# A change to a kernel

A Trainium2 kernel in raw Bass. Each change is traced through the code before it is run; then its result is given, and at the end why.

## The inputs

From the reference program:

~~~python
D_MODEL = 1024
BATCH = 1
SEQ = 512
DEPTH = 1
N_NSA_HEADS = 8
N_KV_HEADS = 2
GQA_GROUP = N_NSA_HEADS // N_KV_HEADS
HEAD_DIM = 64
NSA_WIDTH = N_NSA_HEADS * HEAD_DIM
KV_WIDTH = N_KV_HEADS * HEAD_DIM
N_BRANCHES = 3
N_GATES = N_BRANCHES * N_NSA_HEADS
CMP_BLOCK = 32
CMP_STRIDE = 16
CMP_HIDDEN = 4 * HEAD_DIM
SLC_BLOCK = 64
SLC_TOPK = 16
N_LOCAL_BLOCKS = 2
WINDOW = 512
Q_BLOCK = 128
GMLP_WIDTH = D_MODEL - NSA_WIDTH
N_GMLP_GROUPS = 8
GMLP_GROUP_DIM = GMLP_WIDTH // N_GMLP_GROUPS
GMLP_CHUNK = 128
IN_WIDTH = NSA_WIDTH + 6 * KV_WIDTH + N_GATES + 2 * GMLP_WIDTH
D_FF = ((8 * D_MODEL + 3 * 256 - 1) // (3 * 256)) * 256
N_BUCKETS = 32
REL_MAX_DISTANCE = 128
RMS_EPS = 1e-6
LN_EPS = 1e-5
gather_blocks = jax.vmap(jax.vmap(lambda blocks, ix: blocks[ix]))
D_MIX = D_MODEL
ATTN_WIDTH = D_MIX // 2
N_DIFF_HEADS = 4
DIFF_HEAD_DIM = ATTN_WIDTH // (2 * N_DIFF_HEADS)
DIFF_V_DIM = 2 * DIFF_HEAD_DIM
ATTN_QK = N_DIFF_HEADS * 2 * DIFF_HEAD_DIM
N_EXPERTS = 32
def setup_inputs(seed=0):
    out = dict(first_inputs(seed))
    for name, value in second_inputs(seed + 1).items():
        if name != "x":
            out[name + "_2"] = value
    return out
def setup_inputs(seed=0):
    import zlib
    import numpy as np
    out = dict(_drawn_inputs(seed))
    spreads = {}
    factors = {'cmp_pos_k': 4.787,
     'gmlp_ln_b': 3.734,
     'attn_norm_2': 2.93,
     'q_norm_2': 5.897,
     'k_norm_2': 7.842,
     'lam_q1_2': 3.865,
     'lam_k1_2': 3.141,
     'lam_q2_2': 3.204,
     'lam_k2_2': 5.561,
     'subln_2': 26.304,
     'pool_scale_2': 10.364,
     'b_router_2': 19.168,
     'b_gate_2': 37.183,
     'b_up_2': 54.084,
     'b_down_2': 35.724,
     'ple_gate_norm_2': 34.588,
     'ple_post_norm_2': 36.929,
     'ffn_norm_2': 7.449}
    for name, (base, spread) in spreads.items():
        noise = np.random.default_rng([zlib.crc32(name.encode()), seed]).standard_normal(out[name].shape)
        drawn = base * np.exp(spread * noise) if base else spread * noise
        out[name] = jnp.asarray(drawn.astype(out[name].dtype))
    for name, factor in factors.items():
        out[name] = (out[name] * factor).astype(out[name].dtype)
    return out
~~~

## The kernel

This version passes the check below. Parts that the changes do not touch are left out, as marked.

~~~python
import math
from contextlib import ExitStack
import numpy as np
import concourse.bass as bass
from concourse import mybir
F32 = mybir.dt.float32
F32R = mybir.dt.float32r
BF16 = mybir.dt.bfloat16
I32 = mybir.dt.int32
U32 = mybir.dt.uint32
ALU = mybir.AluOpType
ACT = mybir.ActivationFunctionType
AX = mybir.AxisListType
NEG = -1e30
EPS = 1e-6
# ... lines 16 to 22 left out
DOWN_ROWS = ((0, 4), (4, 4), (8, 3))
DOWN_PRODUCTS = (("A11", 0, 0), ("S2", None, 3), ("A12", 1, 0), ("S3", None, 1), ("S1", None, 0), ("A22", None, 2), ("S4", 1, 512))
DOWN_STEPS = [(p, r) for p in range(7) for r in range(3)]
DOWN_BANKS = (4, 6, 0, 2, 4, 6, 0)
DOWN_BUFS = [0, 2, 1, 3] * 4 + [2, 3, 0, 1, 0]
DOWN_SUMS = [(n, r) for r in range(3) for n in ("S1", "S2")] + [(n, r) for n in ("S3", "S4") for r in range(3)]
SUM_ROWS = ((0, 2), (2, 2), (4, 2), (6, 2), (8, 2), (10, 1))
class Count:
    def __init__(self, sem):
        self.sem, self.n = sem, 0
    def up(self, k=1):
        self.n += k
        return k
# ... lines 36 to 40 left out
    def __init__(self, src, k0, nk, cols, nout, raw=False, gain=None):
        self.src, self.k0, self.nk, self.cols = src, k0, nk, cols
# ... lines 43 to 45 left out
def front_chunks():
    out = []
    def columns(src, cols, nout, nk=8, gain=None):
        for k0 in range(0, nk, 4):
            out.append(Chunk(src, k0, 4, cols, nout, gain=gain))
    def both(src, rows):
        for k0, nk in rows:
# ... lines 53 to 66 left out
        for k0, nk in DOWN_ROWS:
# ... lines 68 to 74 left out
    loaded, last, outs, split, at, users = [0] * 6, [None] * 6, 0, 0, 0, []
    for c, ch in enumerate(out):
        ch.slot = OWN_SLOT[c] if c in OWN_SLOT else (c - sum(q < c for q in OWN_SLOT)) % 3
        ch.old = last[ch.slot]
        last[ch.slot] = c
        loaded[ch.slot] += 16
        ch.loaded = loaded[ch.slot]
        ch.first_out = outs
        outs += ch.nout
        ch.done = outs
        ch.at, at = at, at + (0 if ch.src == "sums" else 128 * ch.nk * ch.w)
        ch.split = None
# ... lines 87 to 102 left out
def program(nc, A):
    ctx = ExitStack()
    with ctx:
# ... lines 106 to 108 left out
        def s(name):
            if name not in sems:
                sems[name] = ctx.enter_context(nc.semaphore(name))
            return sems[name]
        SLOT = 2048
        NS = 6
        RING = sb("RING", [128, NS, SLOT])
        WH = sb("WH", [128, 3, SLOT], F32R)
        WL = sb("WL", [128, 3, SLOT], F32R)
        RA = sb("RA", [128, 8192], F32R)
        X = sb("X", [128, 4, 1024])
        CST = sb("CST", [128, 384])
        IDT, TRIU = CST[:, 0:128], CST[:, 128:256]
# ... lines 122 to 129 left out
        PS = [ctx.enter_context(nc.psum_tensor(f"PS{i}", [128, 512], F32)) for i in range(8)]
# ... lines 131 to 134 left out
        CH = front_chunks()
        SPLIT = {ch.split: ch for ch in CH if not ch.raw}
        def ar(off, n, p0=0, p1=128):
            assert off + n <= NAR, (off + n, NAR)
            return AR[p0:p1, off:off + n]
# ... lines 140 to 143 left out
        SSP = SMALL[:, 20:28]
        SSN = SMALL[:, 28:32]
        MX4, RX4 = SMALL[:, 268:272], SMALL[:, 272:276]
        XP = (RA[:, 0:4096].rearrange("p (k n) -> p k n", k=8), RA[:, 4096:8192].rearrange("p (k n) -> p k n", k=8))
        HID4 = [tuple(v[:, 4 * (z % 2):4 * (z % 2) + 4, 256 * (z // 2):256 * (z // 2) + 256] for v in XP) for z in range(4)]
        AT = {}
# ... lines 150 to 162 left out
        v_c = Count(s("v_chain"))
# ... lines 164 to 182 left out
        def act_split(e, j):
            if j not in SPLIT:
                return
            ch = SPLIT[j]
            n = ch.nk * ch.w
            e.wait_ge(s(f"w_ld{ch.slot}"), ch.loaded)
            if ch.after is not None:
                e.wait_ge(s("p_pr"), ch.after)
            if ch.gain is None:
                x = e.activation(WH[:, ch.buf, 0:n], RING[:, ch.slot, 0:n], ACT.Copy)
            else:
                for k in range(ch.nk):
                    v = slice(ch.w * k, ch.w * k + ch.w)
                    g = ch.gain + ch.k0 + k
                    x = e.activation(WH[:, ch.buf, v], RING[:, ch.slot, v], ACT.Copy, scale=GT[:, g:g + 1])
            x.then_inc(s("w_hi"), 1)
# ... lines 199 to 238 left out
        def split_of(c):
            if CH[c].buf is None:
                return tuple(v[:, 4:8, :] for v in XP)
            return tuple(W[:, CH[c].buf, :].rearrange("p (k n) -> p k n", k=4) for W in (WH, WL))
        def pe_tile(e, c, i, bank, start, stop):
            w = split_of(c)
            for k in range(4):
                x = pe_mm3(e, PS[bank][:, :], tuple(v[:, CH[c].k0 + k, i * 128:i * 128 + 128] for v in XP), tuple(v[:, k, :] for v in w),
                           start and k == 0, stop and k == 3)
            x.then_inc(s("p_pr"), 1)
# ... lines 249 to 254 left out
        XT = {"mix": 0, "mid": 8, "ffn": 16, "mix2": 24, "pool": 32, "qk": 36, "mx": 44, "emb": 48, "gate": 50}
# ... lines 256 to 258 left out
            e.tensor_scalar(M4, src, scale, eps, ALU.mult, ALU.add).then_inc(s("v_m4"), 1)
# ... lines 260 to 263 left out
        def act_put(e, n, j, src, scale=None):
# ... lines 265 to 269 left out
        def dve_put(e, n, j, src, scale=None):
            e.wait_ge(s("a_xt"), n + 1)
            if scale is None:
                e.tensor_tensor(XP[1][:, j, :], src, XP[0][:, j, :].bitcast(F32), ALU.subtract).then_inc(s("v_xt"), 1)
# ... lines 274 to 350 left out
                e.tensor_scalar(M4[:, i:i + 1], M4[:, i:i + 1], EPS, None, ALU.add).then_inc(s("v_m4"), 1)
                dve_out_gain(e, p, c, 1, i, GROW)
            def add(i):
                e.wait_ge(s("g_r4"), jpow(p, "P", i))
                e.wait_ge(v_c.sem, v_c.n)
                e.scalar_tensor_tensor(X[:, i, :], JJ[i], R4[:, i:i + 1], X[:, i, :], ALU.mult, ALU.add).then_inc(s("v_x"), 2)
            def mean(i):
                e.wait_ge(s("a_ss"), 4 * (p + 1) + i + 1)
                e.tensor_scalar(MX4[:, i:i + 1], SSN[:, i:i + 1], 1.0 / 1024, EPS, ALU.mult, ALU.add).then_inc(s("v_m4"), 1)
# ... lines 360 to 415 left out
        MA = RING[:, NS - 3, :].rearrange("p (i n) -> p i n", i=4)
# ... lines 417 to 439 left out
        NM = ATS[:, 64:66]
# ... lines 441 to 446 left out
        def act_start(e):
# ... lines 448 to 457 left out
            for i in range(4):
# ... lines 459 to 461 left out
                e.activation(WK[:, (i % 2) * 1024:(i % 2) * 1024 + 1024], X[:, i, :], ACT.Square,
                             accum_out=SSN[:, i:i + 1]).then_inc(s("a_ss"), 1)
# ... lines 464 to 520 left out
                e.tensor_scalar(M4[:, i:i + 1], SSN[:, i:i + 1], 1.0 / 1024, EPS, ALU.mult, ALU.add).then_inc(s("v_m4"), 1)
# ... lines 522 to 563 left out
        def pe_win(e):
# ... lines 565 to 589 left out
            for n in range(2):
                e.wait_ge(s("v_win"), AT["v_blk"] + 4 * n + 4)
                for c in (6 + 2 * n, 7 + 2 * n):
                    e.wait_ge(s(f"w_ld{CH[c].slot}"), CH[c].loaded)
                    for m in range(2):
                        if c % 2 == 0:
                            e.wait_ge(*((s("a_win"), AT["a_q"] + 1 + 2 * n + m), (s("a_win"), AT["a_kw"] + 1))[n * m])
                        for k in range(8):
                            k0 = 8 * (c % 2) + k
# ... lines 599 to 782 left out
        def dve_cmp_logits(e, i):
            z = i % 2
            lg = LG[z][:, 0:256].rearrange("p (h c) -> p h c", h=8)
            mx = stat(1, z)
# ... lines 787 to 867 left out
        S_B, T_B, O_B = (0, 1), (2, 3), (6, 7)
        def out_part(m, share):
            q = m % share
            return PS[O_B[m // share % 2]][:, 128 * q:128 * q + 128]
# ... lines 872 to 905 left out
        def act_attention(e, u0, units, sum_of, NM, LG, PX, PT, between):
            N = len(units)
            for n in range(N + 3):
# ... lines 909 to 916 left out
                if n < N:
# ... lines 918 to 921 left out
                    e.activation(PX[z][:, 0:w], LG[z][:, 0:w], ACT.Exp, bias=NM[:, z:z + 1], scale=-1.0,
                                 accum_out=sum_of(n)).then_inc(s("a_ex"), 1)
                between(e, n)
        def dve_attention(e, u0, units, bias_of, finish, NM, LG, between, steps, finished):
            for n in range(steps):
                z = n % 2
                if n < len(units):
# ... lines 929 to 932 left out
                    e.tensor_tensor_reduce(out=LG[z][:, 0:w], in0=PS[S_B[z]][:, 0:w], in1=bias_of(units[n])[:, 512 - w:512],
                                           scale=-1.0, scalar=3e38, op0=ALU.add, op1=ALU.min, accum_out=NM[:, z:z + 1]
# ... lines 935 to 940 left out
        NSA = [(i, h, br) for g in range(2) for h in range(4 * g, 4 * g + 4) for pair in ((3, 0), (2, 1)) for br in range(2) for i in pair]
        SECOND = [("q", 4), ("k", 4), ("k", 5), ("k", 6), ("k", 7), ("q", 5), ("q", 6), ("q", 7)]
# ... lines 943 to 957 left out
        def nsa_finish(e, m, u):
# ... lines 959 to 961 left out
            dst = MA[:, i, h * 64:(h + 1) * 64]
# ... lines 963 to 973 left out
            e.scalar_tensor_tensor(dst, ps[:, 64 * g:64 * g + 64], RI[:, c:c + 1], dst, ALU.mult, ALU.add).then_inc(s("v_fin"), 1)
# ... lines 975 to 999 left out
        def pe_nsa(e):
            e.wait_ge(s("v_qs"), 4)
            e.wait_ge(s("v_ks"), 4)
            first = {0: [("v_cl", 7)], 1: [("v_cl", 8)], 2: [("a_cp", 4)], 3: [("v_co", 4)], 6: [("a_win", AT["a_v"] + 3)],
                     7: [("a_win", AT["a_v"] + 4)]}
            pe_attention(e, 0, NSA, nsa_logits, nsa_values, PX, PT, first, pe_nsa_between, share=4)
        def act_nsa_between(e, n):
            if n < 16 and n % 2 == 0:
                kind, m = SECOND[n // 2]
# ... lines 1009 to 1031 left out
        def dve_nsa_between(e, n):
            if n < 16 and n % 2 == 1:
                kind, m = SECOND[n // 2]
# ... lines 1035 to 1177 left out
        def pe_down(e, st):
# ... lines 1179 to 1182 left out
            for half in range(2):
                bank = DOWN_BANKS[p] + half
# ... lines 1185 to 1209 left out
        def dve_hidden_sum(e, n):
            name, r = DOWN_SUMS[n]
            k0, nk = DOWN_ROWS[r]
# ... lines 1213 to 1228 left out
        def dve_weight_sums(e, n):
            k0, nk = SUM_ROWS[n]
# ... lines 1231 to 1249 left out
        def act_hidden(e, st):
            p, r = DOWN_STEPS[st]
            k0, nk = DOWN_ROWS[r]
# ... lines 1253 to 1255 left out
        def dve_hidden(e, st):
            p, r = DOWN_STEPS[st]
            k0, nk = DOWN_ROWS[r]
            hi, lo = (v[:, 0:nk, :] for v in HID4[DOWN_BUFS[st]])
# ... lines 1260 to 1273 left out
        def act_late_squares(e, part):
            (half, i0), sem, v = (((0, 0), "v_c11", 0), ((1, 2), "v_cc", 0), ((0, 2), "v_cc", 2), ((1, 0), "v_cc", 4))[part]
            for i in (i0, i0 + 1):
                e.wait_ge(s(sem), v + i - i0 + 1)
                e.wait_ge(s("a_sp"), 8 + 2 * part + i - i0)
                e.activation(JSW, JJ[i][:, 512 * half:512 * half + 512], ACT.Square,
                             accum_out=SSP[:, 4 * half + i:4 * half + i + 1]).then_inc(s("a_sp"), 1)
# ... lines 1281 to 1290 left out
            e.tensor_scalar(M4[:, i:i + 1], M4[:, i:i + 1], EPS, None, ALU.add).then_inc(s("v_m4"), 1)
# ... lines 1292 to 1300 left out
            e.scalar_tensor_tensor(X[:, i, :], JJ[i], R4[:, i:i + 1], X[:, i, :], ALU.mult, ALU.add).then_inc(s("v_x"), 2)
# ... lines 1302 to 1304 left out
            e.tensor_scalar(MX4[:, i:i + 1], SSN[:, i:i + 1], 1.0 / 1024, EPS, ALU.mult, ALU.add).then_inc(s("v_m4"), 1)
# ... lines 1306 to 1423 left out
        Z = cols(o, 4, 2048); o += 8192
        WB = ar(o, 3072); o += 3072
        DIAG3 = cols(o, 4, 128); o += 512
        AT2 = ar(o, 512); o += 512
        SUB = RING[:, NS - 2, 768:896]
        QKN = RING[:, NS - 2, 896:1024]
        MF = RING[:, NS - 2, 0:512]
        BAND = RING[:, NS - 1, 0:1536].rearrange("p (g a n) -> p g a n", g=4, a=3)
        LAMV = RING[:, NS - 2, 512:768]
        WPL = RING[:, NS - 2, 1024:1536].rearrange("p (g d) -> p g d", g=4)
        POSI = IDX[:, 0:4]
        LM = AT2[:, 0:8]
        J64 = AT2[:, 64:128]
        PF = AT2[:, 8:12]
        ANG = AT2[:, 128:160].rearrange("p (i f) -> p i f", i=4)
        KR = AT2[:, 160:192].rearrange("p (i f) -> p i f", i=4)
        COS = AT2[:, 192:224].rearrange("p (i f) -> p i f", i=4)
        SIN = AT2[:, 224:256].rearrange("p (i f) -> p i f", i=4)
        SQ = AT2[:, 256:320].rearrange("p (i a) -> p i a", i=4)
        SR = AT2[:, 320:384].rearrange("p (i a) -> p i a", i=4)
        FRQ = CST[:, 256:264]
        MAGIC = 12582912.0
        JK = (WB[:, 1024:2048], Z[:, 3, 1024:2048])
# ... lines 1447 to 1457 stand in the diff
        LAM_INIT = 0.8 - 0.6 * math.exp(-0.3 * 0)
        YP = tuple(W[:, 2, :].rearrange("p (k n) -> p k n", k=4) for W in (WH, WL))
        B3 = ar(13568, 1536).bitcast(BF16)
        BB = B3[:, 0:512]
        BRAW = [Z[:, w, 1024:2048] for w in range(3)]
        BRR, BHI = Z[:, 3, 1024:2048], ar(12288, 512).bitcast(BF16)
        def pe_mix2(e):
            XT4 = [X[:, i, :] for i in range(4)]
            for c, i in ((61, 2), (61, 3), (62, 2), (62, 3), (61, 0), (61, 1), (62, 0), (62, 1)):
                e.wait_ge(s("w_lo"), CH[c].split + 1)
                e.wait_ge(s("v_xt"), XT["mix2"] + 2 * LATE.index(i) + 2)
                pe_tile(e, c, i, H0[i], c == 61, c == 62)
# ... lines 1470 to 1472 left out
            pe_project(e, 63, full(H1), XP, 0, 8, {}, {})
            pe_project(e, 64, full(H1), XP, 4, 8, {}, {})
            free = {0: [("a_z", 2)], 1: [("v_z", 2)], 2: [("a_z", 1)], 3: [("v_z", 1)]}
            pe_project(e, 65, full(H0), XP, 0, 8, free, {})
            pe_project(e, 66, full(H0), XP, 4, 8, {}, {})
            free = {4: ("a_z", 3), 5: ("v_z", 3), 6: ("a_z", 4), 7: ("v_z", 4)}
            e.wait_ge(s("w_lo"), CH[67].split + 1)
            for i in range(4):
                e.wait_ge(s(free[4 + i][0]), free[4 + i][1])
                pe_tile(e, 67, i, H1[i], True, False)
# ... lines 1483 to 1486 left out
            e.wait_ge(s("w_lo"), CH[68].split + 1)
# ... lines 1488 to 1541 left out
        def act_mix2(e):
# ... lines 1543 to 1573 left out
            def v_out(c, i):
                bank, col = ((H0[i], 1536), (H1[i], 1024))[c == 68]
# ... lines 1576 to 1617 left out
        def dve_expert_bias(e, w):
            raw, dst = BRAW[w], B3[:, w * 1024:(w + 1) * 1024]
# ... lines 1620 to 1637 left out
        def dve_mix2(e):
# ... lines 1639 to 1671 left out
            for grp in range(2):
# ... lines 1673 to 1677 left out
                for i in ((3, 1), (1, 3))[grp]:
                    e.wait_ge(s("p_pr"), CH[62 + 2 * grp].first_out + (i + 1 if grp else (3, 4, -1, 0)[i]))
                    e.wait_ge(s("g_r4"), jpow(1, "X", i))
                    e.tensor_scalar(Z[:, i, grp * 512:(grp + 1) * 512], PS[(H0, H1)[grp][i]][:, :], RX4[:, i:i + 1], None, ALU.mult
                                    ).then_inc(s("v_z"), 1)
            for i in range(4):
                e.wait_ge(s("a_sq"), i + 1)
                e.tensor_reduce(SQ[:, i, :], JK[i % 2].rearrange("p (a d) -> p a d", d=64), AX.X, ALU.add).then_inc(s("v_sq"), 1)
            e.wait_ge(s("v_sq"), 4)
            e.tensor_scalar(SR, SQ, 1.0 / 64, EPS, ALU.mult, ALU.add).then_inc(s("v_few"), 1)
            e.wait_ge(s("a_few"), AT["a_sr"] + 1)
            e.reciprocal(SR, SR).then_inc(v_c.sem, v_c.up())
# ... lines 1690 to 1710 left out
        DIFF = [(i, h, c) for i in range(4) for h in range(4) for c in range(2)]
        UD = len(NSA)
        def diff_logits(e, pair, ps):
            i, h = pair[0][0:2]
            if i == 0:
                e.wait_ge(s("v_xt"), XT["qk"] + (4 if h == 0 else 2 * h + 2))
            k = slice(0, 128 * (i + 1))
            for n, (a, b) in enumerate(((0, 0), (0, 1), (1, 0))):
                for c in range(2):
                    r = slice(64 * c, 64 * c + 64)
                    x = e.matmul(ps[c][:, k], XP[a][r, h, i * 128:(i + 1) * 128], XP[b][r, 4 + h, k], start=(n == 0), stop=(n == 2))
                    if n == 2:
# ... lines 1723 to 1732 stand in the diff
            z, w = n % 2, diff_width(n // 2)
            e.wait_ge(s("p_s"), UD + n + 1)
            if n >= 2:
                e.wait_ge(s("a_ex"), UD + n - 1)
# ... lines 1737 to 1776 stand in the diff
            e.wait_ge(s("v_mx"), i + 1)
            if i < 3:
                pe_use_free(e, "t", i)
# ... lines 1780 to 1787 stand in the diff
                    e.wait_ge(s("w_lo"), CH[69 + half].split + 1)
                    pe_use_free(e, "f", g)
                a, b = ((0, 0), (0, 1), (1, 0))[part]
                x = e.matmul(PS[use_bank("f", g)][:, :], YP[a][:, k, i * 128:i * 128 + 128], split_of(69 + half)[b][:, k, :],
# ... lines 1792 to 1799 stand in the diff
            first_free.update({b: [("v_xt", XT["qk"] + QK_BANKS.index(b, 6) + 1)] for b in (2, 3)})
            for p in range(19):
                if p < 16:
                    if p:
                        e.wait_ge(s("v_lg"), UD + 2 * p)
                    else:
                        for b in S_B:
# ... lines 1807 to 1814 stand in the diff
                    if q >= 2:
                        e.wait_ge(s("a_pt"), UD + q - 1)
                    else:
# ... lines 1818 to 1870 stand in the diff
                    w = diff_width(q)
                    e.wait_ge(s("p_t"), UD + q + 1)
# ... lines 1873 to 1933 stand in the diff
                e.tensor_tensor(SOR[:, 4 * i:4 * i + 4], SO[:, 4 * i:4 * i + 4], NEGH, ALU.pow).then_inc(s("g_r4"), 1)
        o = 0
        EMB = cols(o, 4, 1024); o_emb = o; o += 4096
# ... lines 1937 to 2004 left out
        def vx(i, h):
            return VX_O + LAST.index((i, h)) + 1
        def sp_route(e):
            e.wait_ge(s("v_x"), VX_F)
# ... lines 2009 to 2015 left out
            for n, c in ((1, 70), (2, 71), (0, 72)):
                e.wait_ge(s("w_lo"), CH[c].split + 1)
                sp_expert_load(e, n, n, 0)
            e.wait_ge(s("v_mx"), 4)
# ... lines 2020 to 2028 left out
            for i in range(4):
                e.wait_ge(s("v_x"), vx(i, 1))
                e.dma_start(acc_d[i * 128:(i + 1) * 128, :], X[:, i, :]).then_inc(s("d_acc"), 16)
                e.wait_ge(s("a_xs"), i + 1)
                e.dma_start(xs_d[i * 128:(i + 1) * 128, :], XS[i]).then_inc(s("d_xs"), 16)
# ... lines 2034 to 2048 stand in the diff
                if n == 0:
                    e.wait_ge(s("a_pt"), UD + 15)
                elif n < 5:
                    e.wait_ge(s("a_rx"), n)
                elif n == 7:
                    e.wait_ge(s("a_rx"), 5)
                for j in range(4):
                    x = e.transpose(PS[ROWS_BANK[n]][:, j * 128:(j + 1) * 128], X[:, i, (4 * half + j) * 128:(4 * half + j + 1) * 128], IDT)
                x.then_inc(s("p_rx"), 1)
            def logits(i, js=range(8)):
                e.wait_ge(s("a_rx"), 2 * i + 1 + js[-1] // 4)
                if i == 0:
                    e.wait_ge(s("a_pt"), UD + 16)
                    e.wait_ge(s("v_wr"), 1)
                elif i < 3:
# ... lines 2064 to 2074 left out
                                 start=(j == 0), stop=(j == i))
                x.then_inc(s("p_be"), 1)
            def list_first(i):
                e.wait_ge(s("v_pa"), i + 1)
# ... lines 2079 to 2089 stand in the diff
            logits(0)
            rows_T(1, 0)
            product(2, 1)
            rows_T(1, 1)
            before(0)
            product(3, 0)
            logits(1)
            rows_T(2, 0)
            rows_T(2, 1)
            rows_T(3, 0)
            logits(2)
            before(1)
            product(3, 1)
# ... lines 2103 to 2106 left out
            rows_T(3, 1)
# ... lines 2108 to 2141 left out
        def act_route(e):
# ... lines 2143 to 2147 left out
            def squares(i):
                e.wait_ge(s("v_x"), vx(i, 1))
                if i:
                    e.wait_ge(s("a_ss"), 12 + i)
                if i < 3:
                    e.activation(XG, X[:, i, :], ACT.Square, accum_out=SSN[:, i:i + 1]).then_inc(s("a_ss"), 1)
                else:
                    e.wait_ge(s("a_s3"), 1)
                    e.activation(XG[:, 512:1024], X[:, i, 512:1024], ACT.Square, accum_out=SSN[:, i:i + 1]).then_inc(s("a_ss"), 1)
            def squares_first():
                e.wait_ge(s("v_x"), vx(3, 0))
                e.wait_ge(s("a_ss"), 15)
                e.activation(XG[:, 0:512], X[:, 3, 0:512], ACT.Square, accum_out=SSP[:, 0:1]).then_inc(s("a_s3"), 1)
            def rows(i):
                e.wait_ge(s("g_r4"), POW["moe"] + i)
                e.wait_ge(s("v_xg"), i + 1)
                e.activation(XS[i], XS[i], ACT.Copy, scale=R4[:, i:i + 1]).then_inc(s("a_xs"), 1)
# ... lines 2165 to 2181 left out
            e.wait_ge(s("p_pr"), CH[72].done)
            act_expert_half(e, 0, 0)
            act_expert_half(e, 0, 1)
            e.wait_ge(s("v_route"), AT["v_gk"] + 1)
            e.activation(GK, GK, ACT.Exp).then_inc(s("a_few"), 1)
            e.dma_start(PP, A["p_2"][0, 0].rearrange("(i p) c -> p i c", p=128)).then_inc(s("d_p"), 16)
        def dve_steps(e, dst, src, tmp, lims):
            e.tensor_scalar(dst, src, lims[0], None, ALU.is_ge).then_inc(v_c.sem, v_c.up())
            for n, v in enumerate(lims[1:]):
# ... lines 2191 to 2194 left out
                x = e.tensor_tensor(dst, dst, tmp, ALU.add)
# ... lines 2196 to 2198 left out
        def dve_route_constants(e):
            e.memset(LIST[:, 48:64], 768)
            e.memset(ATD, 0.0)
            e.memset(SELB[:, 0:128], 1.0).then_inc(s("v_selb"), 1)
            e.tensor_copy(IDB, IDT).then_inc(v_c.sem, v_c.up())
            for w in range(3):
# ... lines 2205 to 2214 stand in the diff
                    e.tensor_scalar(M4[:, i:i + 1], SSN[:, i:i + 1], SSP[:, 0:1], 1.0 / 1024, ALU.add, ALU.mult
                                    ).then_inc(v_c.sem, v_c.up())
                    e.wait_ge(v_c.sem, v_c.n)
                    e.tensor_scalar(M4[:, i:i + 1], M4[:, i:i + 1], EPS, None, ALU.add).then_inc(s("v_m4"), 1)
                else:
                    e.tensor_scalar(M4[:, i:i + 1], SSN[:, i:i + 1], 1.0 / 1024, EPS, ALU.mult, ALU.add).then_inc(s("v_m4"), 1)
            def rows(i):
                e.tensor_tensor(XS[i], X[:, i, :], GROW, ALU.mult).then_inc(s("v_xg"), 1)
# ... lines 2223 to 2238 left out
            def places(i):
                e.wait_ge(s("p_be"), i + 1)
                e.tensor_tensor(J4, OHK[:, i, :, :], mid(PS[6][:, 0:32], 4), ALU.mult).then_inc(v_c.sem, v_c.up())
                e.wait_ge(v_c.sem, v_c.n)
# ... lines 2243 to 2273 stand in the diff
            best(3)
            places(3)
            e.wait_ge(s("p_li"), 1)
            e.tensor_scalar(LTMP, PS[7][:, 32:64], -512.0, 768.0, ALU.mult, ALU.add).then_inc(v_c.sem, v_c.up())
            e.wait_ge(v_c.sem, v_c.n)
            e.tensor_tensor(LIST[:, 0:32], LTMP, PS[7][:, 0:32], ALU.add).then_inc(s("v_route"), 1)
            e.tensor_tensor(GK, MX8[:, :, 0:4], MX8[:, :, 0:1].broadcast_to([128, 4, 4]), ALU.subtract).then_inc(s("v_route"), 1)
# ... lines 2281 to 2285 left out
            dve_expert_half(e, 0, 0, 5)
# ... lines 2287 to 2291 left out
            dve_expert_half(e, 0, 1, 6)
# ... lines 2293 to 2302 left out
            e.tensor_reduce(GS, GK, AX.X, ALU.add).then_inc(v_c.sem, v_c.up())
            e.wait_ge(v_c.sem, v_c.n)
            e.reciprocal(GS, GS).then_inc(v_c.sem, v_c.up())
# ... lines 2306 to 2310 left out
            e.tensor_tensor(GR1, fl(GK), GB[:, 0, :], ALU.subtract).then_inc(v_c.sem, v_c.up())
# ... lines 2312 to 2314 left out
            e.tensor_tensor(GB[:, 2, :], GR1, GB[:, 1, :], ALU.subtract).then_inc(v_c.sem, v_c.up())
# ... lines 2316 to 2319 left out
        def dve_route_blocks2(e):
            e.wait_ge(v_c.sem, v_c.n)
            e.tensor_reduce(OVK, J16, AX.X, ALU.add).then_inc(v_c.sem, v_c.up())
# ... lines 2323 to 2325 left out
            e.tensor_tensor(OVK, OVK, EK, ALU.subtract).then_inc(v_c.sem, v_c.up())
# ... lines 2327 to 2359 left out
        def act_expert_half(e, m, c):
            v = slice(1024 * c, 1024 * c + 1024)
            if c == 0:
                e.wait_ge(s(f"m_ld{m}"), 16)
                if m == 1:
                    e.wait_ge(s("p_pr"), CH[70].done)
            e.activation(WH[:, m, v], RING[:, m, v], ACT.Copy).then_inc(s("m_hi"), 1)
        def dve_expert_half(e, m, c, hi):
            v = slice(1024 * c, 1024 * c + 1024)
            e.wait_ge(s("m_hi"), hi)
            x = e.tensor_tensor(WL[:, m, v], RING[:, m, v], WH[:, m, v].bitcast(F32), ALU.subtract)
            if c == 1:
                x.then_inc(s("m_lo"), 1)
# ... lines 2373 to 2433 left out
                e.tensor_tensor(PPT[1][:, j, :], PS[6 + j][:, :], PPT[0][:, j, :].bitcast(F32), ALU.subtract).then_inc(s("v_xt"), 1)
# ... lines 2435 to 2493 left out
        def pe_hidden_T(e, h, it, b, bank):
            e.wait_ge(s("v_h"), it * 2 + (b * 2 + h + 3))
            e.wait_ge(s("v_htl"), it * 2 + (b * 2 + h + 1))
            for j in range(4):
                x = e.transpose(PS[bank][:, j * 128:(j + 1) * 128], HH[:, 512 * h + j * 128:512 * h + (j + 1) * 128], IDT)
            x.then_inc(s("p_ht"), 1)
        def pe_expert(e, it, b):
# ... lines 2501 to 2513 left out
            pe_hidden_T(e, 0, it, b, 6)
# ... lines 2515 to 2523 left out
            e.wait_ge(s("a_yy"), it * 2 + (b * 2 + 1))
            e.wait_ge(s("v_htl"), it * 2 + (b * 2 + 3))
            split_done(8)
            pe_gemm(e, 8, 4, H2, False, 0, False)
# ... lines 2528 to 2539 stand in the diff
            split_done(11)
            pe_gemm(e, 11, 4, H2, False, 4, True)
            split_done(12)
            pe_gemm(e, 12, 5, H2, False, 4, True)
        def act_expert(e, it, b):
# ... lines 2545 to 2550 left out
            def hidden(h, bank):
                e.wait_ge(s("p_ht"), it * 2 + (b * 2 + h + 3))
                e.wait_ge(s("p_mm"), it * 24 + (b * 24 + (20, 26)[h] - 24 + MM_LEAD))
                e.activation(halves(HTH, h), PS[bank][:, :], ACT.Copy).then_inc(s("a_hth"), 1)
# ... lines 2555 to 2565 left out
            for hb in range(2):
                e.wait_ge(s("p_xg"), it * 2 + (b * 2 + hb + 3))
                e.activation(halves(XH, hb), PS[hb][:, :], ACT.Copy).then_inc(s("a_xh"), 1)
# ... lines 2569 to 2576 left out
            e.activation(YY[:, 0:512], PS[4][:, :], ACT.Copy, scale=GCOL).then_inc(s("a_yy"), 1)
            split(15)
            e.wait_ge(s("p_mm"), it * 24 + (b * 24 + 26 + MM_LEAD))
            e.activation(YY[:, 512:1024], PS[5][:, :], ACT.Copy, scale=GCOL).then_inc(s("a_yy"), 1)
        def dve_expert(e, it, b):
            def split(m):
                dve_expert_split(e, m, it * 24 + (b * 24 + 2 * m + 2))
            def up(h):
                hh = HH[:, 512 * h:512 * h + 512]
                e.wait_ge(s("p_mm"), it * 24 + (b * 24 + 8 * h + 8 + MM_LEAD))
                e.wait_ge(s("p_ht"), it * 2 + (b * 2 + h + 1))
                e.tensor_scalar(hh, PS[2 * h + 1][:, :], 8.0, -6.0, ALU.min, ALU.max).then_inc(s("v_u"), 1)
                e.wait_ge(s("v_u"), it * 2 + (b * 2 + h + 3))
                e.wait_ge(s("a_sig"), it * 2 + (b * 2 + h + 3))
                e.scalar_tensor_tensor(hh, G2[h], GATE_TOP, hh, ALU.min, ALU.mult).then_inc(s("v_h"), 1)
            def hidden(h, bank):
                e.wait_ge(s("a_hth"), it * 2 + (b * 2 + h + 1))
                e.tensor_tensor(halves(HTL, h), PS[bank][:, :], halves(HTH, h).bitcast(F32), ALU.subtract).then_inc(s("v_htl"), 1)
# ... lines 2595 to 2908 left out
    for ch in chunks:
# ... lines 2910 to 2949 left out
~~~

## The check

Each version is built for the chip and then run in the instruction-level simulator with its race detector on. The run must end, and the outputs must be finite and agree with the reference within bounds. A version can fail by a data race, a semaphore race, a deadlock, NaN or inf, wrong values, a read of memory that it has not written, or a refusal by the build. The simulator fills memory that was never written with NaN and refuses most reads of bytes that still belong to an earlier tile.

## Change 1, to the kernel above

~~~diff
--- before.py
+++ after.py
@@ -1447,11 +1447,11 @@
         ROT = WB[:, 2048:2560].rearrange("p (n a f) -> p n a f", n=4, a=16)
         MX = Z[:, :, 0:512]
         LG2 = [WB[:, 512 * n:512 * n + 512] for n in range(2)]
-        PX2 = [WB[:, 1024 + 512 * n:1536 + 512 * n] for n in range(2)]
+        PX2 = [[v[:, 512 * c:512 * c + 512] for c in range(2)] for v in (WB[:, 1024:2048], ar(12288, 1024))]
         PT2 = [WB[:, 2048 + 512 * n:2560 + 512 * n] for n in range(2)]
-        PW2 = [ar(12288 + 512 * n, 512) for n in range(2)]
         RS2 = AT2[:, 384:416]
-        RI2 = AT2[:, 416:448]
+        RI2 = AT2[:, 416:432]
+        SQ2 = AT2[:, 432:448]
         SO, SOR = AT2[:, 16:32], AT2[:, 32:48]
         NM2 = AT2[:, 64:66]
         PLT = [WB[:, 0:512], WB[:, 512:1024]]
@@ -1723,10 +1723,13 @@
                         x.then_inc(s("p_s"), 1)
         def diff_width(q):
             return 128 * (DIFF[2 * q][0] + 1)
+        def diff_out(q):
+            bank = (6, 7, 6, (7, 7, 6, 0)[q % 4])[q // 4]
+            return PS[bank][:, 128 * (q % 4):128 * (q % 4) + 128]
         def diff_values(e, q):
             i, h = DIFF[2 * q][0:2]
             for j in range(i + 1):
-                x = e.matmul(out_part(q, 1), PT2[q % 2][:, j * 128:(j + 1) * 128], Z[:, j, 1024 + h * 128:1152 + h * 128],
+                x = e.matmul(diff_out(q), PT2[q % 2][:, j * 128:(j + 1) * 128], Z[:, j, 1024 + h * 128:1152 + h * 128],
                              start=(j == 0), stop=(j == i))
             x.then_inc(s("p_o"), 1)
         def dve_diff_logits(e, n):
@@ -1737,40 +1740,35 @@
             e.tensor_tensor_reduce(out=LG2[z][:, 0:w], in0=PS[S_B[z]][:, 0:w], in1=MF[:, 512 - w:512], scale=-1.0, scalar=3e38,
                                    op0=ALU.add, op1=ALU.min, accum_out=NM2[:, z:z + 1]).then_inc(s("v_lg"), 1)
         def dve_diff_weights(e, q):
-            m, w = 2 * q, diff_width(q)
-            e.wait_ge(s("a_ex"), UD + m + 2)
-            e.reciprocal(RI2[:, m:m + 2], RS2[:, m:m + 2]).then_inc(v_c.sem, v_c.up())
-            e.wait_ge(v_c.sem, v_c.n)
-            e.tensor_scalar(RI2[:, m + 1:m + 2], RI2[:, m + 1:m + 2], RS2[:, m:m + 1], LM[:, 5:6], ALU.mult, ALU.mult
+            w = diff_width(q)
+            first, second = PX2[q % 2]
+            e.wait_ge(s("a_ex"), UD + 2 * q + 2)
+            e.reciprocal(RI2[:, q:q + 1], RS2[:, 2 * q + 1:2 * q + 2]).then_inc(v_c.sem, v_c.up())
+            e.wait_ge(v_c.sem, v_c.n)
+            e.tensor_scalar(RI2[:, q:q + 1], RI2[:, q:q + 1], RS2[:, 2 * q:2 * q + 1], LM[:, 5:6], ALU.mult, ALU.mult
                             ).then_inc(v_c.sem, v_c.up())
-            if q >= 2:
-                e.wait_ge(s("p_t"), UD + q - 1)
-            e.wait_ge(v_c.sem, v_c.n)
-            e.scalar_tensor_tensor(PW2[q % 2][:, 0:w], PX2[1][:, 0:w], RI2[:, m + 1:m + 2], PX2[0][:, 0:w], ALU.mult, ALU.add
+            e.wait_ge(v_c.sem, v_c.n)
+            e.scalar_tensor_tensor(first[:, 0:w], second[:, 0:w], RI2[:, q:q + 1], first[:, 0:w], ALU.mult, ALU.add
                                    ).then_inc(s("v_pw"), 1)
-        def dve_diff_finish(e, q):
-            i, h = DIFF[2 * q][0:2]
-            dst = MX[:, i, h * 128:(h + 1) * 128]
-            e.wait_ge(s("p_o"), UD + q + 1)
-            e.tensor_scalar(dst, out_part(q, 1), RI2[:, 2 * q:2 * q + 1], None, ALU.mult).then_inc(s("v_fin"), 1)
-            if q < 15:
-                return
-            e.wait_ge(s("v_fin"), UD + q + 1)
-            e.tensor_tensor_reduce(out=DIAG3[:, 0, :], in0=dst, in1=dst, scale=1.0, scalar=0.0, op0=ALU.mult, op1=ALU.add,
-                                   accum_out=SO[:, 4 * i + h:4 * i + h + 1]).then_inc(v_c.sem, v_c.up())
-        FILL = [12] * 2 + [6] * 4 + [4] * 12
-        USES = [("f", 0), ("f", 1), ("f", 2), ("f", 3), ("f", 4), ("f", 5), ("f", 6), ("f", 7), ("t", 0), ("t", 1), ("t", 2)]
+        FILL = [9] + [8] * 3 + [7] * 9
+        AHEAD = [0] * 13 + [4] * 3 + [12]
+        USES = [("f", 0), ("f", 1), ("f", 2), ("f", 3), ("f", 4), ("f", 5), ("f", 6), ("t", 0), ("f", 7),
+                ("t", 1), ("o", 0), ("o", 1), ("t", 2)]
         LAST = ((0, 0), (1, 0), (0, 1), (1, 1), (2, 0), (2, 1), (3, 0), (3, 1))
         VX_F, VX_O = 16, 24
-        FILLED = [sum(FILL[:n + 1]) // 12 for n in range(len(FILL))] + [8] * (40 - len(FILL))
+        def done_by(counts, p):
+            return sum(counts[:p + 1]) // 12
         def use_bank(kind, i):
-            return 7 if (kind, i) == ("t", 3) else 4 + USES.index((kind, i)) % 2
+            return 6 if (kind, i) == ("t", 3) else 4 + USES.index((kind, i)) % 2
+        OUT_BANK = {(0, 0): use_bank("o", 0), (1, 0): use_bank("o", 1), (0, 1): 1, (1, 1): 0, (2, 0): 5, (2, 1): 4, (3, 0): 1, (3, 1): 0}
         def pe_use_free(e, kind, i):
             n = USES.index((kind, i)) - 2
             if n >= 0:
                 k, j = USES[n]
                 if k == "f":
                     e.wait_ge(s("v_x"), VX_F + j + 1)
+                elif k == "o":
+                    e.wait_ge(s("v_x"), VX_O + j + 1)
                 else:
                     e.wait_ge(s("v_xt"), XT["mx"] + j + 1)
         def pe_mx_T(e, i):
@@ -1780,8 +1778,8 @@
             for j in range(4):
                 x = e.transpose(PS[use_bank("t", i)][:, j * 128:(j + 1) * 128], MX[:, i, j * 128:(j + 1) * 128], IDT)
             x.then_inc(s("p_xt"), 1)
-        def pe_diff_between(e, n):
-            for q in range(sum(FILL[:n]), sum(FILL[:n + 1])):
+        def pe_diff_fill(e, p):
+            for q in range(sum(FILL[:p]), sum(FILL[:p + 1])):
                 g, k, part = q // 12, q % 12 // 3, q % 3
                 half, i = g // 4, g % 4
                 if q % 12 == 0:
@@ -1792,8 +1790,17 @@
                              start=(q % 12 == 0), stop=(q % 12 == 11))
                 if q % 12 == 11:
                     x.then_inc(s("p_pr"), 1)
-            if n in (19, 27, 35):
-                pe_mx_T(e, (n - 19) // 8)
+            for q in range(sum(AHEAD[:p]), sum(AHEAD[:p + 1])):
+                i, k, part = q // 12, q % 12 // 3, q % 3
+                if q % 12 == 0:
+                    e.wait_ge(s("w_lo"), CH[71].split + 1)
+                    e.wait_ge(s("v_xt"), XT["mx"] + i + 1)
+                    pe_use_free(e, "o", i)
+                a, b = ((0, 0), (0, 1), (1, 0))[part]
+                x = e.matmul(PS[use_bank("o", i)][:, :], XP[a][:, CH[71].k0 + k, i * 128:i * 128 + 128], split_of(71)[b][:, k, :],
+                             start=(q % 12 == 0), stop=(q % 12 == 11))
+                if q % 12 == 11:
+                    x.then_inc(s("p_pr"), 1)
         def pe_diff(e):
             e.wait_ge(s("a_z"), 12)
             first_free = {b: [("v_xt", XT["qk"] + QK_BANKS.index(b, 2) + 1)] for b in (0, 1)}
@@ -1807,8 +1814,6 @@
                             for sem, v in first_free[b]:
                                 e.wait_ge(s(sem), v)
                     diff_logits(e, DIFF[2 * p:2 * p + 2], [PS[b] for b in S_B])
-                pe_diff_between(e, 2 * p)
-                pe_diff_between(e, 2 * p + 1)
                 if 2 <= p < 18:
                     q = p - 2
                     e.wait_ge(s("v_pw"), q + 1)
@@ -1818,53 +1823,44 @@
                         for sem, v in first_free[T_B[q]]:
                             e.wait_ge(s(sem), v)
                     for j in range(DIFF[2 * q][0] + 1):
-                        x = e.transpose(PS[T_B[q % 2]][:, j * 128:(j + 1) * 128], PW2[q % 2][:, j * 128:(j + 1) * 128], IDT)
+                        x = e.transpose(PS[T_B[q % 2]][:, j * 128:(j + 1) * 128], PX2[q % 2][0][:, j * 128:(j + 1) * 128], IDT)
                     x.then_inc(s("p_t"), 1)
+                pe_diff_fill(e, p)
+                if p in (9, 13, 17):
+                    pe_mx_T(e, (p - 9) // 4)
                 if p >= 3:
                     q = p - 3
                     e.wait_ge(s("a_pt"), UD + q + 1)
-                    if q >= 2:
-                        e.wait_ge(s("v_fin"), UD + q - 1)
+                    if q in (8, 12, 14):
+                        e.wait_ge(s("v_mx"), {8: 1, 12: 2, 14: 3}[q])
+                    if q == 15:
+                        e.wait_ge(s("v_lg"), UD + 31)
                     diff_values(e, q)
         def act_mx_high(e, i):
             e.wait_ge(s("p_xt"), XT["mx"] + i + 1)
             e.activation(XP[0][:, 0:4, 128 * i:128 * i + 128], PS[use_bank("t", i)][:, :].rearrange("p (k n) -> p k n", k=4), ACT.Copy
                          ).then_inc(s("a_xt"), 1)
-        def act_diff_between(e, n):
-            if n in (21, 29, 37):
-                act_mx_high(e, (n - 21) // 8)
-            q = (n - 9) // 2
-            if n % 2 and 0 <= q < 15:
-                i, h = DIFF[2 * q][0:2]
-                e.wait_ge(s("v_fin"), UD + q + 1)
-                if q:
-                    e.wait_ge(s("a_so"), q)
-                e.activation(DIAG3[:, 1, :], MX[:, i, h * 128:(h + 1) * 128], ACT.Square, accum_out=SO[:, 4 * i + h:4 * i + h + 1]
-                             ).then_inc(s("a_so"), 1)
-            if n == 1:
-                act_split(e, 66)
-            if n == 14:
-                act_split(e, 67)
-            if n in (19, 22):
-                act_expert_half(e, 1, (19, 22).index(n))
-            if n in (23, 27):
-                act_expert_half(e, 2, (23, 27).index(n))
-            if n == 32:
-                ch = CH[72]
-                e.wait_ge(s(f"w_ld{ch.slot}"), ch.loaded)
-                e.wait_ge(s("p_s"), UD + 32)
-                e.activation(XP[0][:, 4:8, :].rearrange("p k n -> p (k n)"), RING[:, ch.slot, :], ACT.Copy).then_inc(s("w_hi"), 1)
+        def act_diff_square(e, q):
+            i, h = DIFF[2 * q][0:2]
+            e.wait_ge(s("p_o"), UD + (14 if i == 3 and h < 2 else q + 1 if i == 3 else 4 * i + 4))
+            if q:
+                e.wait_ge(s("a_so"), q)
+            e.activation(DIAG3[:, 1, :], diff_out(q), ACT.Square, accum_out=SO[:, 4 * i + h:4 * i + h + 1]).then_inc(s("a_so"), 1)
         def act_diff(e):
             e.wait_ge(s("p_xt"), XT["qk"] + 8)
             e.wait_ge(s("v_rot"), 4)
-            for p in range(19):
-                for n in (2 * p, 2 * p + 1):
-                    if n < 32:
-                        w = diff_width(p)
+            for p in range(20):
+                if p in (7, 11, 15):
+                    act_diff_square(e, p - 7)
+                    act_diff_square(e, p - 6)
+                if p < 16:
+                    w = diff_width(p)
+                    for c in range(2):
+                        n = 2 * p + c
                         e.wait_ge(s("v_lg"), UD + n + 1)
-                        if p:
-                            e.wait_ge(s("v_pw"), p)
-                        e.activation(PX2[n % 2][:, 0:w], LG2[n % 2][:, 0:w], ACT.Exp, bias=NM2[:, n % 2:n % 2 + 1], scale=-1.0,
+                        if p >= 2:
+                            e.wait_ge(s("p_t"), UD + p - 1)
+                        e.activation(PX2[p % 2][c][:, 0:w], LG2[c][:, 0:w], ACT.Exp, bias=NM2[:, c:c + 1], scale=-1.0,
                                      accum_out=RS2[:, n:n + 1]).then_inc(s("a_ex"), 1)
                 if 2 <= p < 18:
                     q = p - 2
@@ -1873,61 +1869,90 @@
                     if q >= 2:
                         e.wait_ge(s("p_o"), UD + q - 1)
                     e.activation(PT2[q % 2][:, 0:w], PS[T_B[q % 2]][:, 0:w], ACT.Copy).then_inc(s("a_pt"), 1)
-                act_diff_between(e, 2 * p)
-                act_diff_between(e, 2 * p + 1)
+                if p in (7, 11, 15):
+                    act_diff_square(e, p - 5)
+                    act_diff_square(e, p - 4)
+                if p == 17:
+                    act_diff_square(e, 12)
+                    act_diff_square(e, 13)
+                if p >= 18:
+                    act_diff_square(e, p - 4)
+                if p in (10, 14, 18):
+                    act_mx_high(e, (p - 10) // 4)
+                if p == 0:
+                    act_split(e, 66)
+                if p == 7:
+                    act_split(e, 67)
+                if p in (13, 14):
+                    act_expert_half(e, 1, p - 13)
+                if p in (16, 18):
+                    act_expert_half(e, 2, (p - 16) // 2)
+                if p == 17:
+                    ch = CH[72]
+                    e.wait_ge(s(f"w_ld{ch.slot}"), ch.loaded)
+                    e.wait_ge(s("p_s"), UD + 32)
+                    e.activation(XP[0][:, 4:8, :].rearrange("p k n -> p (k n)"), RING[:, ch.slot, :], ACT.Copy).then_inc(s("w_hi"), 1)
             act_mx_high(e, 3)
         def dve_mx_mean(e, i):
-            e.wait_ge(v_c.sem, v_c.n)
-            e.wait_ge(s("a_so"), (4, 8, 12, 15)[i])
-            e.tensor_scalar(SO[:, 4 * i:4 * i + 4], SO[:, 4 * i:4 * i + 4], 1.0 / 128, EPS, ALU.mult, ALU.add).then_inc(s("v_m4"), 1)
+            l1 = RS2[:, 8 * i:8 * i + 8:2]
+            e.scalar_tensor_tensor(SQ2[:, 4 * i:4 * i + 4], l1, EPS, l1, ALU.mult, ALU.mult).then_inc(v_c.sem, v_c.up())
+            e.wait_ge(v_c.sem, v_c.n)
+            e.wait_ge(s("a_so"), 4 * i + 4)
+            so = SO[:, 4 * i:4 * i + 4]
+            e.scalar_tensor_tensor(so, so, 1.0 / 128, SQ2[:, 4 * i:4 * i + 4], ALU.mult, ALU.add).then_inc(s("v_m4"), 1)
         def dve_mx_norm(e, i):
             e.wait_ge(s("g_r4"), POW["sub"] + i)
             for h in range(4):
-                dst = MX[:, i, h * 128:(h + 1) * 128]
-                x = e.scalar_tensor_tensor(dst, dst, SOR[:, 4 * i + h:4 * i + h + 1], SUB, ALU.mult, ALU.mult)
+                x = e.scalar_tensor_tensor(MX[:, i, h * 128:(h + 1) * 128], diff_out(4 * i + h), SOR[:, 4 * i + h:4 * i + h + 1], SUB,
+                                           ALU.mult, ALU.mult)
             x.then_inc(s("v_mx"), 1)
         def dve_mx_low(e, i):
             v = (slice(None), slice(0, 4), slice(128 * i, 128 * i + 128))
             e.wait_ge(s("a_xt"), XT["mx"] + i + 1)
             e.tensor_tensor(XP[1][v], PS[use_bank("t", i)][:, :].rearrange("p (k n) -> p k n", k=4), XP[0][v].bitcast(F32), ALU.subtract
                             ).then_inc(s("v_xt"), 1)
-        def dve_diff_between(e, n):
-            for g in range(FILLED[n - 1] if n else 0, FILLED[n]):
+        def dve_route_add(e, i, h):
+            v = X[:, i, 512 * h:512 * h + 512]
+            e.wait_ge(s("p_pr"), CH[71].first_out + LAST.index((i, h)) + 1)
+            e.tensor_tensor(v, v, PS[OUT_BANK[i, h]][:, :], ALU.add).then_inc(s("v_x"), 1)
+        def dve_diff_between(e, p):
+            for g in range(done_by(FILL, p - 2) if p > 1 else 0, done_by(FILL, p - 1) if p else 0):
                 half, i = g // 4, g % 4
                 v = X[:, i, 512 * half:512 * half + 512]
                 e.wait_ge(s("p_pr"), CH[69 + half].first_out + i + 1)
                 e.tensor_tensor(v, v, PS[use_bank("f", g)][:, :], ALU.add).then_inc(s("v_x"), 1)
-            if n in (16, 24, 32, 38):
-                dve_mx_mean(e, (n - 16 + 2) // 8)
-            if n in (17, 25, 33):
-                dve_mx_norm(e, (n - 17) // 8)
-            if n in (22, 30, 38):
-                dve_mx_low(e, (n - 22) // 8)
-            if n == 2:
+            if p in (16, 17):
+                dve_route_add(e, p - 16, 0)
+            if p == 0:
                 dve_split(e, 66)
-            if n == 15:
+            if p == 7:
                 dve_split(e, 67)
-            if n in (20, 23):
-                dve_expert_half(e, 1, (20, 23).index(n), (20, 23).index(n) + 1)
+            if p in (14, 15):
+                dve_expert_half(e, 1, p - 14, p - 13)
         def dve_diff(e):
             e.wait_ge(s("v_rot"), 4)
             e.wait_ge(s("v_sq"), 4)
             e.sem_inc(s("m_lo"), LO_LEAD)
-            for p in range(20):
-                if 1 <= p <= 16:
-                    dve_diff_weights(e, p - 1)
+            for p in range(19):
                 if p < 16:
                     dve_diff_logits(e, 2 * p)
                     dve_diff_logits(e, 2 * p + 1)
-                if p >= 4:
-                    dve_diff_finish(e, p - 4)
-                dve_diff_between(e, 2 * p)
-                dve_diff_between(e, 2 * p + 1)
+                if p in (8, 12, 16):
+                    dve_mx_mean(e, p // 4 - 2)
+                if 1 <= p <= 16:
+                    dve_diff_weights(e, p - 1)
+                dve_diff_between(e, p)
+                if p in (8, 12, 16):
+                    dve_mx_norm(e, p // 4 - 2)
+                if p in (10, 14, 18):
+                    dve_mx_low(e, (p - 10) // 4)
+                if p == 17:
+                    ch = CH[72]
+                    e.wait_ge(s("w_hi"), ch.split + 1)
+                    hi, lo = (v[:, 4:8, :].rearrange("p k n -> p (k n)") for v in XP)
+                    e.tensor_tensor(lo, RING[:, ch.slot, :], hi.bitcast(F32), ALU.subtract).then_inc(s("w_lo"), 1)
+            dve_mx_mean(e, 3)
             dve_mx_norm(e, 3)
-            ch = CH[72]
-            e.wait_ge(s("w_hi"), ch.split + 1)
-            hi, lo = (v[:, 4:8, :].rearrange("p k n -> p (k n)") for v in XP)
-            e.tensor_tensor(lo, RING[:, ch.slot, :], hi.bitcast(F32), ALU.subtract).then_inc(s("w_lo"), 1)
         def pool_diff(e):
             for i in range(4):
                 e.wait_ge(s("v_m4"), POW["sub"] + i)
@@ -2034,15 +2059,15 @@
             e.wait_ge(s("v_route"), AT["v_eov"] + 1)
         def pe_route(e):
             def product(i, h):
-                if i == 0:
-                    e.wait_ge(s("w_lo"), CH[71 + h].split + 1)
-                    e.wait_ge(*((s("v_xt"), XT["mx"] + 3), (s("v_x"), VX_F + 8))[h])
-                elif i == 1:
-                    e.wait_ge(s("v_lg"), UD + 31 + h)
+                e.wait_ge(s("w_lo"), CH[71 + h].split + 1)
+                if (i, h) in ((0, 1), (1, 1)):
+                    e.wait_ge(s("v_lg"), UD + 32 - i)
+                elif i == 2:
+                    e.wait_ge(*((s("v_x"), vx(1, 0)), (s("v_xt"), XT["mx"] + 3))[h])
                 else:
-                    e.wait_ge(s("v_x"), vx(i - 2, h))
+                    e.wait_ge(s("v_x"), vx(1, 1))
                 e.wait_ge(s("v_xt"), XT["mx"] + i + 1)
-                pe_tile(e, 71 + h, i, 4 * (1 - i % 2) + h, True, True)
+                pe_tile(e, 71 + h, i, OUT_BANK[i, h], True, True)
             def rows_T(i, half):
                 n = 2 * i + half
                 e.wait_ge(s("v_x"), vx(i, half))
@@ -2079,11 +2104,9 @@
                 for k in range(4):
                     x = e.matmul(PS[7][:, 0:64], SLOT1[i][:, k, :], OHM[:, i, k, :, :], start=(i == 0 and k == 0), stop=(i == 3 and k == 3))
                 return x
-            product(0, 0)
-            product(1, 0)
+            rows_T(0, 0)
             product(0, 1)
             pe_mx_T(e, 3)
-            rows_T(0, 0)
             product(1, 1)
             rows_T(0, 1)
             product(2, 0)
@@ -2205,10 +2228,6 @@
                 x = e.tensor_copy(SEL3[0:96, w, :, :], mid(IDT[0:96, 32 * w:32 * w + 32], 3))
             x.then_inc(s("v_selb"), 1)
         def dve_route(e):
-            def add(i, h):
-                v = X[:, i, 512 * h:512 * h + 512]
-                e.wait_ge(s("p_pr"), CH[71].first_out + LAST.index((i, h)) + 1)
-                e.tensor_tensor(v, v, PS[4 * (1 - i % 2) + h][:, :], ALU.add).then_inc(s("v_x"), 1)
             def mean(i):
                 e.wait_ge(s("a_ss"), 12 + i + 1)
                 if i == 3:
@@ -2243,31 +2262,29 @@
                 e.tensor_reduce(POSK[:, i, :], J4, AX.X, ALU.add).then_inc(v_c.sem, v_c.up())
                 e.wait_ge(v_c.sem, v_c.n)
                 e.tensor_tensor(SLOT1[i], mid(IOT, 4), bc(POSK[:, i, :], 128), ALU.is_equal).then_inc(s("v_pa"), 1)
-            add(0, 0)
-            add(1, 0)
-            add(0, 1)
+            dve_route_add(e, 0, 1)
             dve_mx_low(e, 3)
             dve_route_constants(e)
-            add(1, 1)
+            dve_route_add(e, 1, 1)
             mean(0)
             e.wait_ge(s("d_rt"), 16 * 5)
             e.tensor_tensor(WR, WR, bc(GT[:, 24:32], 32), ALU.mult).then_inc(s("v_wr"), 1)
             rows(0)
             mean(1)
-            add(2, 0)
+            dve_route_add(e, 2, 0)
             best(0)
             rows(1)
             dve_expert_half(e, 2, 0, 3)
-            add(2, 1)
+            dve_route_add(e, 2, 1)
             places(0)
             dve_expert_half(e, 2, 1, 4)
-            add(3, 0)
+            dve_route_add(e, 3, 0)
             mean(2)
             rows(2)
             best(1)
             best(2)
             places(1)
-            add(3, 1)
+            dve_route_add(e, 3, 1)
             places(2)
             mean(3)
             rows(3)
@@ -2528,12 +2545,12 @@
             e.wait_ge(s("a_yy"), it * 2 + (b * 2 + 2))
             split_done(9)
             pe_gemm(e, 9, 5, H2, False, 0, False)
-            pe_hidden_T(e, 1, it, b, 7)
             e.wait_ge(s("v_xl"), it * 2 + (b * 2 + 4))
             e.wait_ge(s("a_sig"), it * 2 + (b * 2 + 4))
             e.wait_ge(s("v_u"), it * 2 + (b * 2 + 4))
             e.wait_ge(s("d_bb"), it * 64 + (b * 64 + 128))
             pe_bias(e, range(4)).then_inc(s("p_bias"), 1)
+            pe_hidden_T(e, 1, it, b, 7)
             split_done(10)
             pe_gemm(e, 10, 0, X2, True, 0, False)
             e.wait_ge(s("v_htl"), it * 2 + (b * 2 + 4))
~~~

### Trace

1. Hunks in order.
- H1: `PX2` becomes four buffers, in `WB[:,1024:2048]` and `ar(12288,1024)`. `PW2` goes, `RI2` shrinks to 16 columns, `SQ2` is new.
- H2: `diff_out(q)` packs outputs into banks 6, 7, 0.
- H3: weights are combined in place. `dve_diff_finish` (`v_fin`) goes. New `FILL`, `AHEAD`, `USES`, `OUT_BANK`; ("t",3) moves to bank 6.
- H4/H5: fill runs per p, with early products of chunk 71 and moved `pe_mx_T`.
- H6/H7: transposes read `PX2`; new waits on `v_mx` and `v_lg`; ScalarE squares read PSUM; Exp waits on `p_t`.
- H8: ScalarE and VectorE schedules; mean and norm read raw outputs; chunk 72's low part moves to p=17.
- H9–H12: route products and adds use `OUT_BANK`.
- H13: `pe_hidden_T(e,1,…,7)` moves after `pe_bias`.

2. Arithmetic. The output is now l1 times the old one. Mean of squares plus EPS·l1², raised to −1/2, cancels l1. `RS2[:,8i:8i+8:2]` picks l1 of four heads. Does VectorE read `RS2` early? Mean(i) at p=8+4i follows weights(4i+6), which waited `a_ex` ≥ UD+8i+14. `SQ2` 432:448 is written before its read, behind `v_c`.

3. Counts. `FILL` sums to 9+24+63=96, eight groups. Cumulative 9,17,25,33,40,47,54,61,68,75,82,89,96, so groups end at p=1,2,4,6,7,9,11,12. `AHEAD` gives o0 at p=13–15, o1 at p=16. VectorE adds group g one p after its end; o0 at p=16, o1 at 17. `v_x` order: VX_F+1..8, then 25, 26, matching `LAST`. `p_pr`: eight fill increments, then (0,0), (1,0), then the route's (0,1), (1,1), (2,0), (2,1), (3,0), (3,1), also `LAST`.

4. Banks 4/5 by `USES` index: f0..f6 alternate 4,5,…,4; t0=5, f7=4, t1=5, o0=4, o1=5, t2=4. TensorE order: f5 (bank 5) ends p=9, t0 follows and waits the f5 add (VectorE p=10). f6 (bank 4, starts p=10) waits f4. f7 starts p=11, waits the f6 add at VectorE p=12. t1 (p=13) waits mx_low(0); o0 waits f7; o1 waits mx_low(1); t2 waits `v_x` 25. Each reuse has its reader's semaphore.

5. Cycle at t0? TensorE p=9 issues logits(9), then t0 needs `v_mx` 1 (VectorE p=8) and the f5 add (VectorE p=10). VectorE p=10 first runs `dve_diff_logits(e, 20)`, waiting `p_s` ≥ UD+21, which TensorE gives only at p=10, after t0. This hinges on when f5 is added.

6. Recount. `done_by(FILL,p)` = cumulative through p, //12: p=8: 68//12=5; p=9: 75//12=6. VectorE at p covers range(done_by(p−2), done_by(p−1)). p=9: range(61//12=5, 5), empty. p=10: range(5,6), g=5. So the f5 add is at VectorE p=10. `USES.index(("t",0))` = 7, minus 2 = 5, ("f",5): `e.wait_ge(s("v_x"), VX_F + j + 1)` = 22. That wait is reached through the printed lines `if i < 3: pe_use_free(e, "t", i)` in `pe_mx_T`, called at `if p in (9, 13, 17)`.

7. The value of `v_x`. The fill adds increment by 1 each, and `vx` starts at VX_O=24=VX_F+8, so f_j brings VX_F+j+1. Value 22 arrives only with the g=5 add; no other increment of `v_x` lies in the diff phase before it. Does the passing code agree? There `pe_use_free` uses the same formula and route waits `VX_F + 8`, so the base is 16.

8. Order on VectorE at p=10: `dve_diff_logits(e, 20)`, `dve_diff_logits(e, 21)`, weights(9), then `dve_diff_between(e, 10)`. The first holds `e.wait_ge(s("p_s"), UD + n + 1)` = UD+21. `diff_logits` increments `p_s` twice per p (`if n == 2`, c=0,1): through p=9 the count is UD+20, consistent with `p_s` ≥ UD+32 for p=15. TensorE at p=9 runs logits(9), transposes q=7, fill(9), then `pe_mx_T(e, 0)`, where it stops on `v_x` ≥ 22. Logits(10) come after it in the same instruction stream. VectorE stops on UD+21 ahead of the add that gives 22. The cycle: t0 → f5 add → VectorE logits 20 → TensorE logits(10) → t0.

9. Could the same pattern stop earlier, or is the pattern misread? Fill starts, q multiple of 12, against the add of g−2:
- f2 starts q=24, p=2 (17..24); needs f0, VectorE p=2, which needs logits(2), already issued. Closed.
- f3 q=36, p=4; needs f1, VectorE p=3. Closed.
- f4 q=48, p=6; f2 ends q=35 at p=4, added p=5. Closed.
- f5 q=60, p=7 (54..60); f3 ends q=47 at p=6, added p=7, logits(7) issued. VectorE p=7 runs weights(6), needing `a_ex` UD+14 from ScalarE p=6; logits 14 needs UD+13. Both precede ScalarE's p=7 squares. Closed.
- f6 q=72, p=9 (68..74), which corrects step 4's p=10; f4 ends q=59 at p=7, added p=8. Closed.
Every earlier wait refers to a VectorE trip no later than TensorE's own. Only t0 at p=9 needs trip 10, because f5 ends at q=71 inside p=9 itself.

10. ScalarE before p=9: square(0) at p=7 waits `p_o` UD+4, values(3) at TensorE p=6, which needs `a_pt` UD+4 from ScalarE p=5. No earlier stop. `act_split(e, 66)` at p=0 waits on `ch.after`, whose value is left out.

11. A race before the stop? Bank 6 holds q=0..3; squares start after all four land. Bank 7 takes q=4.. meanwhile, a different bank. VectorE norm(0) reads bank 6 behind `g_r4`, behind mean, behind `a_so` 4, so it follows ScalarE's reads. Exp into `PX2[p%2]` waits `p_t` UD+p−1, the transpose of p−2, which waited `v_pw` p−1 and so covers VectorE's read of `second`. Exp reading `LG2`/`NM2` keeps `v_lg` and `a_ex`. The dropped `v_fin` wait guarded reuse of banks now not reused until q=8, which has `v_mx` 1. First Exp now writes `ar(12288,…)`, shared with `BHI`: `act_diff` waits `v_rot` 4, and the position of `dve_expert_bias` relative to it is left out.

12. Later places, briefly. `diff_out` for q=12..15 gives banks 7,7,6,0 at columns 0,128,256,384, guarded by `v_mx` 2, 3 and `v_lg` UD+31. New VectorE operands have at most one PSUM tensor input each and SBUF outputs. `pe_bias` now precedes a transpose into bank 7; its waits are unchanged. Neither the outputs of q=12..15 nor the moved transpose into bank 7 is reached on the reading of step 8.

13. Weighing. The cycle of step 8 rests only on printed lines and holds on every schedule: TensorE at `v_x` ≥ 22, VectorE at `p_s` ≥ UD+21. No race before p=9 is shown by the printed lines; the `BHI` overlap is only possible. The forecast is a deadlock at TensorE's p=9 of `pe_diff`.

Verdict before the run: it deadlocks (chance of passing: 3 in 100).

### Result

The version deadlocked.

~~~text
DeadlockException: Deadlock detected!
simulate(): machine quiescent with 40 timeline(s) still parked — deadlock:
  core 0 I-10085: parked on SemWait { wait: SyncWait { sync_type: semaphore, id: 164, ant_name: Some("p_s"), wait_mode: sem_ge_imm, wait_value: Some(85), wait_reg: None }, receive_overhead_ns: 11 }
  core 0 I-10838: parked on SemWait { wait: SyncWait { sync_type: semaphore, id: 243, ant_name: Some("v_m4"), wait_mode: sem_ge_imm, wait_value: Some(23), wait_reg: None }, receive_overhead_ns: 35 }
  core 0 I-242: parked on SemWait { wait: SyncWait { sync_type: semaphore, id: 108, ant_name: Some("w_lo"), wait_mode: sem_ge_imm, wait_value: Some(69), wait_reg: None }, receive_overhead_ns: 0 }
  core 0 I-5256: parked on SemWait { wait: SyncWait { sync_type: semaphore, id: 122, ant_name: Some("v_x"), wait_mode: sem_ge_imm, wait_value: Some(22), wait_reg: None }, receive_overhead_ns: 29 }
[cut]
~~~

## Trying a fix

Step 8 found it: `v_x` 22 is t0's wait for f5, and `p_s` 85 is UD+21 with UD=64. f7 repeats it at p=11, where it follows f6's end within the same fill. Adding each group in its ending trip cures both; moving only `pe_mx_T` leaves f7 stuck.

~~~diff
--- before.py
+++ after.py
@@ -1917,5 +1917,5 @@
             e.tensor_tensor(v, v, PS[OUT_BANK[i, h]][:, :], ALU.add).then_inc(s("v_x"), 1)
         def dve_diff_between(e, p):
-            for g in range(done_by(FILL, p - 2) if p > 1 else 0, done_by(FILL, p - 1) if p else 0):
+            for g in range(done_by(FILL, p - 1) if p else 0, done_by(FILL, p)):
                 half, i = g // 4, g % 4
                 v = X[:, i, 512 * half:512 * half + 512]
~~~

f5 and f6 are now added in VectorE trips 9 and 11. Their logits come before t0 and before f7's start on TensorE, so neither wait closes a cycle. The adds keep their order, `p_pr` counts and `v_x` values, and all eight still precede (0,0). The new risk is VectorE waiting for the same trip's fill, whose inputs come no later. A hidden fault may remain in the `BHI` overlap or in the moved `pe_hidden_T`, which rest on left-out lines. Chance of passing: 77 in 100.

The patched version passed the check.

The run confirms that the one-line range patch ends the deadlock and that no fault behind it fails the check; the patched version was not run on a chip. It cures the fault and keeps all of the change except the one-trip slack between a group's last product and its add. That moving only `pe_mx_T` "leaves f7 stuck" was not run. No other place needs mending.

## Why change 1 failed

The rule comes from the code: each engine passes its waits in program order, so two waits on two engines never clear when the increment that each needs stands behind the other.

The earlier `pe_use_free` used the same wait for a fill group. There t0 at n=19 waited on group 6, which VectorE added at n=14, five steps earlier.

A chip would hang too: the program is built with these waits, and the Trainium skill, "Debugging Trainium Hangs", lists unsatisfiable semaphore waits as a cause of hangs.

The trace in hindsight. The forecast of the trace was right, and step 8 decided it.

Step 4's "f6 (bank 4, starts p=10)" is false: q=72 falls in p=9, as step 9 corrected. Step 11's "First Exp now writes `ar(12288,…)`" is false: p=0 writes `WB[:, 1024:2048]`, and `ar(12288, 1024)` is first written at p=1.

Step 4 noted f7 at p=11 waiting on VectorE's p=12 but missed that this is a second cycle. Step 2's "Mean(i) at p=8+4i follows weights(4i+6)" holds only for i=0..2: `dve_mx_mean(e, 3)` runs after the loop, behind weights(15), which waited `a_ex` ≥ UD+32.

Steps 10 and 11 rested on left-out lines (`ch.after`, the place of `dve_expert_bias`). The patched version keeps the `BHI` overlap and the moved `pe_hidden_T`, and its simulator run reported no race and no deadlock.

To carry over. When work in a hand-pipelined raw Bass loop is moved between trips, find for each wait the trip on which the other engine gives the increment. Then check whether any wait that the other engine must pass before that increment needs, directly or through a third engine, something that the waiting engine issues only later.
